# A change to a kernel

A Trainium2 kernel in raw Bass. Each change is traced through the code before it is run; then its result is given, and at the end why.

## The inputs

From the reference program:

~~~python
D_MODEL = 1024
BATCH = 1
SEQ = 256
DEPTH = 2
HEAD_DIM = 64
ROPE_THETA = 10000.0
RMS_EPS = 1e-6
QBLK = 128
NEG_INF = -1e30
GRID_W = 64
NA_HEADS = 8
NA_ROWS = 8
NA_COLS = 16
NA_WIDTH = NA_HEADS * HEAD_DIM
MLA_HEADS = 8
MLA_Q_RANK = 256
MLA_KV_RANK = 128
MLA_NOPE = 64
MLA_ROPE = 32
MLA_V = 64
DIL_PAIRS = ((128, 1), (512, 4), (2048, 16))
DIL_GROUPS = len(DIL_PAIRS)
DIL_HEADS = D_MODEL // HEAD_DIM
D_FF = 4 * D_MODEL
N_EVEN = (DEPTH + 1) // 2
N_ODD = DEPTH // 2
EVEN_IN = 3 * NA_WIDTH + MLA_Q_RANK + MLA_KV_RANK + MLA_ROPE
EVEN_MIX = NA_WIDTH + MLA_HEADS * MLA_V
ODD_IN = DIL_GROUPS * 3 * DIL_HEADS * HEAD_DIM
ODD_MIX = DIL_HEADS * HEAD_DIM
DEPTH_2 = 1
LRU_WIDTH = 512
LRU_HEADS = 8
LRU_HEAD_DIM = LRU_WIDTH // LRU_HEADS
LRU_CONV = 4
LRU_C = 8.0
MOBA_HEADS = 8
MOBA_HEAD_DIM = 64
MOBA_WIDTH = MOBA_HEADS * MOBA_HEAD_DIM
MOBA_BLOCK = 256
MOBA_TOPK = 3
MOBA_Q_CHUNK = 16
MEM_LEN = 256
XATTN_HEADS = 4
XATTN_HEAD_DIM = 128
N_BRANCH = 3
FFN_CONV = 3
def setup_inputs(seed=0):
    out = dict(first_inputs(seed))
    for name, value in second_inputs(seed + 1).items():
        if name != "x":
            out[name + "_2"] = value
    return out
def setup_inputs(seed=0):
    import zlib
    import numpy as np
    out = dict(_drawn_inputs(seed))
    spreads = {}
    factors = {'ev_q_norm': 4.441,
     'ev_kv_norm': 2.824,
     'mix_norm_gain_2': 3.376,
     'lru_b_a_2': 30.812,
     'lru_b_x_2': 8.0,
     'mem_norm_gain_2': 8.0,
     'ffn_norm_gain_2': 4.158,
     'ffn_conv_b_2': 5.937,
     'final_norm_gain_2': 8.071,
     'lru_conv_b_2': 3.485}
    for name, (base, spread) in spreads.items():
        noise = np.random.default_rng([zlib.crc32(name.encode()), seed]).standard_normal(out[name].shape)
        drawn = base * np.exp(spread * noise) if base else spread * noise
        out[name] = __import__('jax').numpy.asarray(drawn.astype(out[name].dtype))
    for name, factor in factors.items():
        out[name] = (out[name] * factor).astype(out[name].dtype)
    return out
~~~

## The kernel

This version passes the check below. Parts that the changes do not touch are left out, as marked.

~~~python
import numpy as np
import concourse.bass as bass
from concourse import mybir
from contextlib import ExitStack
F32 = mybir.dt.float32
F32R = mybir.dt.float32r
ALU = mybir.AluOpType
ACT = mybir.ActivationFunctionType
AX = mybir.AxisListType
P = 128
S = 256
D = 1024
EPS = 1e-6
NEG = -1e30
RAW = 5
PARTS = 3
VECS = [("mix0", 8), ("mix1", 8), ("mlp0", 8), ("mlp1", 8), ("fin1", 8), ("mixb", 8), ("memg", 8),
# ... lines 18 to 65 left out
class Engine:
    def __init__(self, sem):
        self.sem, self.count, self.queue, self.seen = sem, 0, [], {}
    def wait(self, *marks):
        for mark in marks:
# ... lines 71 to 73 left out
            if self.seen.get(sem.name, 0) < value:
                self.seen[sem.name] = value
                self.queue.append(lambda e, s=sem, v=value: e.wait_ge(s, v))
    def do(self, fn, *marks, mark=True):
        self.wait(*marks)
        if not mark:
            self.queue.append(fn)
            return None
        self.count += 1
        self.queue.append(lambda e, f=fn: f(e).then_inc(self.sem, 1))
        return (self.sem, self.count)
    def last(self):
        return (self.sem, self.count)
# ... lines 87 to 89 left out
class Loader:
# ... lines 91 to 93 left out
    def load(self, sem, out, in_, *marks):
        self.engine.wait(*marks)
        n = self.counts[sem.name] = self.counts.get(sem.name, 0) + 16
        self.engine.queue.append(lambda e: e.dma_start(out, in_).then_inc(sem, 16))
        return (sem, n)
class Split:
# ... lines 100 to 105 stand in the diff
        plan.append((name, w[k0:k0 + kc * P, c0:c0 + cols].rearrange("(c p) n -> p c n", p=P), kc, cols, split))
    we, wo, w2 = A["ev_w_in"][0], A["od_w_in"][0], A["w_in_2"][0]
    def heads(j):
        for n, c in (("q", 0), ("k", 512), ("v", 1024)):
            add("a" + n, we, 0, 8, c + 256 * j, 256)
    heads(0)
    add("cq", we, 0, 8, 1536, 256)
    add("ckv", we, 0, 8, 1792, 160)
# ... lines 114 to 124 stand in the diff
                add(name, w, 8 * k * P, 8, 256 * j, 256)
    def mlp(layer):
# ... lines 127 to 151 stand in the diff
    down("fd", A["w_ffn_down_2"][0], 24)
    return plan
def build(nc, A, out):
    with ExitStack() as ctx:
# ... lines 156 to 160 left out
        vat, nvec = columns(VECS)
# ... lines 162 to 168 left out
        XT = sb("XT", [P, 8, S])
        XH, XL = sb("XH", [P, 8, S], F32R), sb("XL", [P, 8, S], F32R)
        OH, OL = sb("OH", [P, 8, S], F32R), sb("OL", [P, 8, S], F32R)
        with nc.sbuf_tensor("BIG", [P, 16384], F32) as BIG:
            pass
        HH, HL = sb("HH", [P, 8192], F32R), sb("HL", [P, 8192], F32R)
# ... lines 175 to 179 left out
        TB = [sb(f"TB{i}", [P, 512]) for i in range(2)]
# ... lines 181 to 187 left out
        V = sb("V", [P, nvec])
        FV = sb("FV", [P, nfvec])
        lru = sb("lru", [P, 40])
        GG = sb("GG", [P, 8])
        ps = [ctx.enter_context(nc.psum_tensor(f"ps{i}", [P, 512], F32)) for i in range(8)]
        s_pe, s_act, s_dve, s_pool = sem("s_pe"), sem("s_act"), sem("s_dve"), sem("s_pool")
        s_raw = [sem(f"s_raw{i}") for i in range(RAW)]
# ... lines 195 to 199 left out
        bank_free, bank_at = [None] * 8, [0]
        def bank():
            i = bank_at[0] % 8
            bank_at[0] += 1
            free, bank_free[i] = bank_free[i], "held"
            assert free != "held"
            return i, free
# ... lines 207 to 211 left out
        def copy(e, out, in_, *marks, scale=None):
            if e is act:
                return act.do(lambda x: x.activation(out, in_, ACT.Copy, scale=1.0 if scale is None else scale), *marks)
            if scale is not None:
                return e.do(lambda x: x.tensor_scalar(out, in_, scale, None, ALU.mult), *marks)
            return e.do(lambda x: x.tensor_copy(out, in_), *marks)
        def tt(e, out, a, b, op, *marks):
            return e.do(lambda x: x.tensor_tensor(out, a, b, op), *marks)
        def stt(out, a, s, b, op0, op1, *marks):
            return dve.do(lambda x: x.scalar_tensor_tensor(out=out, in0=a, scalar=s, in1=b, op0=op0, op1=op1), *marks)
        def ts(e, out, a, s1, s2, op0, op1, *marks):
            if s2 is None:
                return e.do(lambda x: x.tensor_scalar(out, a, s1, None, op0), *marks)
            return e.do(lambda x: x.tensor_scalar(out, a, s1, s2, op0, op1), *marks)
        def fn(out, in_, f, *marks, **kw):
            return act.do(lambda e: e.activation(out, in_, f, **kw), *marks)
        def recip(out, in_, *marks):
            return dve.do(lambda e: e.reciprocal(out, in_), *marks)
        def f32(ap):
            return ap.bitcast(F32)
        def pair(ap):
            return ap.rearrange("p (m t) -> p m t", m=2)
        def twice(r):
            return r.unsqueeze(1).broadcast_to([P, 2, S])
        def big(at, n, *shape):
            v = BIG[:, at:at + n]
            return v.rearrange("p (a b) -> p a b", a=shape[0]) if shape else v
        def part(t, at, n):
            return t[:, at:at + n * S].rearrange("p (a b) -> p a b", a=n)
# ... lines 241 to 247 stand in the diff
            if n >= len(plan):
                return
# ... lines 250 to 256 stand in the diff
            k = parts_at[0] % PARTS
# ... lines 258 to 267 stand in the diff
            taken[0] += 1
            while len(slabs) < min(n + 3, len(plan)):
                prepare()
            assert slabs[n][0] == name, (slabs[n][0], name)
            return slabs[n][1:]
        def product(out, l, r, flag, *marks, first=True, last=True):
            pe.wait(*marks)
            n = len(l)
            for c in range(n):
                for k, (a, b) in enumerate(((0, 0), (1, 0), (0, 1))):
                    end = k == 2 and c == n - 1
                    done = mm(out, l[c][a], r[c][b], first and k == 0 and c == 0, last and end,
                              l[c][2 + a], r[c][2 + b], mark=(flag and end))
            return done
        def operand(x, cols=None):
            n = len(x.hi)
            sl = (lambda v: v) if cols is None else (lambda v: v[:, cols[0]:cols[1]])
            return [(sl(x.hi[c]), sl(x.lo[c]), x.mh[c], x.ml[c]) for c in range(n)]
        def features(name, x):
            hi, lo, mh, ml, k = take(name)
            b, free = bank()
            for m in range(2):
                w = [(hi[:, c, m * P:m * P + P], lo[:, c, m * P:m * P + P], mh, ml) for c in range(len(x.hi))]
                done = product(ps[b][:, m * S:m * S + S], w, operand(x), m == 1, free)
            release(k, done)
            return b, done
        def tokens(name, x):
            hi, lo, mh, ml, k = take(name)
# ... lines 296 to 306 left out
            def add(self, x, *marks, scale=None):
                w = x.shape[1] * S
                first, self.at = self.at == 0, self.at + x.shape[1]
                to = self.acc if first else SQ[:, 2, :]
                tv = to[:, 0:w].rearrange("p (m t) -> p m t", t=S)
                free = self.free if first else sq_free[0]
                if scale is None:
                    m = fn(tv, x, ACT.Square, free, *marks)
                else:
                    for c in range(x.shape[1]):
                        m = fn(tv[:, c, :], x[:, c, :], ACT.Square, free, *marks, scale=scale[c])
                if not first:
                    m = sq_free[0] = tt(dve, self.acc[:, 0:w], self.acc[:, 0:w], to[:, 0:w], ALU.add, m, self.mark)
                self.mark, self.w = m, w
# ... lines 321 to 347 left out
        def gain(name, c):
            return V[:, vat[name] + c:vat[name] + c + 1]
        def gained(x, src, c, g, *marks, dilated=False):
            if dilated:
                for t in range(2):
                    v = src.rearrange("p (n a t) -> p t a n", a=8, t=2)[:, t]
                    h = x.hi[c][:, t * P:t * P + P].rearrange("p (a n) -> p a n", a=8)
                    l = x.lo[c][:, t * P:t * P + P].rearrange("p (a n) -> p a n", a=8)
                    x.mh[c] = copy(act, h, v, *marks, scale=g)
                    x.ml[c] = stt(l, v, g, f32(h), ALU.mult, ALU.subtract, x.mh[c], *marks)
                return
            x.mh[c] = copy(act, x.hi[c], src, *marks, scale=g)
            x.ml[c] = stt(x.lo[c], src, g, f32(x.hi[c]), ALU.mult, ALU.subtract, x.mh[c], *marks)
# ... lines 361 to 369 left out
        def stage_a(u):
# ... lines 371 to 377 left out
            for k, (lo, hi) in enumerate(u.parts):
                nm = st[:, k:k + 1]
                if u.bias is not None:
# ... lines 381 to 384 left out
                    src, sgn = sn, -1.0
                else:
                    m = dve.do(lambda e, lo=lo, hi=hi, nm=nm: e.tensor_reduce(
                        nm, ps[b][:, lo:hi], AX.X, ALU.max, negate=True), done, st_free[u.slot])
                    src, sgn = ps[b], 1.0
# ... lines 390 to 410 left out
        def stage_d(u):
# ... lines 412 to 423 left out
            x.mh[c] = copy(act, h, v, done)
            x.ml[c] = bank_free[b] = tt(dve, l, v, f32(h), ALU.subtract, x.mh[c])
        def turned(v):
            return v.rearrange("p (r c) -> p r c", c=64)[:, :, ::-1]
        def attend(us, fill=()):
            fill, n = list(fill), len(us)
            for s in range(max(n + 3, len(fill))):
# ... lines 431 to 444 stand in the diff
        c_x = [dma_sp.load(s_x, xrow[:, t, :], A["x"][0, t * P:(t + 1) * P, :]) for t in range(2)][-1]
        def vec(k, row, src):
            row -= 0 if k else 16
            return dma_act.load(s_vec, rows_[row:row + src.shape[0], k, :], src)
        def r128(ap, pattern):
            return ap.rearrange(pattern, p=P)
        for nm, src in (("fin1", A["norm_final"]), ("mixb", A["mix_norm_gain_2"][0]),
                        ("memg", A["mem_norm_gain_2"][0]), ("ffng", A["ffn_norm_gain_2"][0]),
                        ("fin2", A["final_norm_gain_2"]), ("qn", A["ev_q_norm"][0]), ("kvn", A["ev_kv_norm"][0]),
                        ("cb", A["lru_conv_b_2"][0]), ("lam", A["lru_lambda_2"][0])):
            vec(0, vat[nm], r128(src, "(c p) -> c p"))
# ... lines 456 to 466 left out
        NB = BIG[:, 12288:16384].rearrange("p (t h i k) -> p t h i k", t=2, h=8, i=4)
        rpb = A["ev_rpb"]
        for r in range(4):
            dst = NB[64 * (r % 2):64 * (r % 2) + 64, r // 2]
            for h in range(8):
                src = bass.AP(rpb.tensor, rpb.offset + h * 465 + (7 - r) * 31 - 48, [[1, 64], [31, 4], [1, 64]])
                c_bias = dma_pool.load(s_bias, dst[:, h], src)
        k_ones = dve.do(lambda e: e.memset(ones[:, :], 1.0))
        b, free = bank()
        done = turn(ps[b][:, 0:16], rows_[0:16, 2, :], c_mix, c_id, free, mark=True)
        k_mix = bank_free[b] = copy(dve, V[:, 0:16], ps[b][:, 0:16], done)
        def turn_in(src, here, c2):
            b, free = bank()
            for c in range(2):
                for t in range(2):
                    cc = 2 * c2 + c
                    done = turn(ps[b][:, c * S + t * P:c * S + t * P + P], src[t][:, cc * P:(cc + 1) * P],
                                here, c_id, free, mark=(c == 1 and t == 1))
            return b, done
        X = Split(chunks(XH), chunks(XL))
        O = Split(chunks(OH), chunks(OL))
        n0 = Norm(0)
        for c2 in range(4):
# ... lines 490 to 500 left out
        qpw = big(10752, 512).rearrange("p (c h d) -> p c h d", c=2, h=8)
# ... lines 502 to 505 left out
        def first_slab(j, n):
            b, done = (tokens if n == "v" else features)("a" + n, X)
            if not root0:
                root0["r"], root0["c"], root0["m"] = n0.root(cols=True)
            r, m_r = root0["r"], root0["m"]
            if n == "q":
                for m in range(2):
                    k = stt(QA[:, 2 * j + m, :].rearrange("p (r c) -> p r c", c=64), turned(ps[b][:, m * S:m * S + S]), 0.125,
                            turned(r), ALU.mult, ALU.mult, done, m_r)
            elif n == "k":
                k = tt(dve, KA[:, 2 * j:2 * j + 2, :], pair(ps[b][:, :]), twice(r), ALU.mult, done, m_r)
            else:
                for t in range(2):
                    k = copy(act, VA[:, t, 256 * j:256 * j + 256], ps[b][:, t * S:t * S + S], done, m_r,
                             scale=root0["c"][:, t:t + 1])
            bank_free[b] = root0[(j, n)] = k
        lat = {}
        def latent_q():
# ... lines 524 to 527 left out
        def latent_kv():
            hi, lo, mh, ml, k = take("ckv")
            kw = []
            for w, dst, mk in ((hi, OWH, mh), (lo, OWL, ml)):
# ... lines 532 to 538 left out
                kw.append((o, m))
            b, free = bank()
            w = [(hi[:, c, 0:P], lo[:, c, 0:P], mh, ml) for c in range(8)]
            done = product(ps[b][:, 0:S], w, operand(X), True, free)
            k_ck = bank_free[b] = tt(dve, CK[:, 0, :], ps[b][:, 0:S], root0["r"], ALU.mult, done)
            r1, _, m_r1 = lat["nq"].root()
            for c in range(2):
                lat["cq"] = stt(CQ[:, c, :], CQ[:, c, :], gain("qn", c), r1, ALU.mult, ALU.mult, m_r1, k_vec)
# ... lines 547 to 560 stand in the diff
            a2 = tt(dve, KR, t[:, 0:S], t[:, S:512], ALU.add, a2)
            lat["kr"] = tt(dve, KR, KR, root0["r"], ALU.mult, a2)
            r2, _, m_r2 = lat["nk"].root()
            lat["ck"] = stt(CK[:, 0, :], CK[:, 0, :], gain("kvn", 0), r2, ALU.mult, ALU.mult, m_r2, k_vec)
        def mla_q():
            view, i, here = take("uq")
            wv = view.rearrange("p c (h d) -> p c h d", h=8)
# ... lines 568 to 574 stand in the diff
                    h = 4 * j + 2 * m
                    for c in range(2):
                        done = mm(ps[b][:, m * S:(m + 1) * S], qnw[:, c, h:h + 2, :].rearrange("p h d -> p (h d)"),
                                  CQ[:, c, :], c == 0, c == 1, w2, free, lat["cq"], mark=(m == 1 and c == 1))
                lat["qn"] = bank_free[b] = copy(act, QN[:, 2 * j:2 * j + 2, :], pair(ps[b][:, :]), done, scale=96.0 ** -0.5)
            for j in range(2):
                b, free = bank()
                for m in range(2):
                    for c in range(2):
                        l = (qrw if m == 0 else qpw)[:, c, 4 * j:4 * j + 4, :].rearrange("p h d -> p (h d)")
# ... lines 585 to 589 left out
        def mla_kv():
            view, i, here = take("ukv")
            wv = view[:, 0, :].rearrange("p (h d) -> p h d", h=8)
            w3 = pool.do(lambda e: e.tensor_copy(knw, wv[:, :, 0:64]), here)
            for j in range(2):
                b, free = bank()
                for m in range(2):
                    h = 4 * j + 2 * m
                    done = mm(ps[b][:, m * S:(m + 1) * S], knw[:, h:h + 2, :].rearrange("p h d -> p (h d)"),
                              CK[:, 0, :], True, True, w3, here, free, lat["ck"], mark=(m == 1))
                lat["kn"] = bank_free[b] = copy(act, KN[:, 2 * j:2 * j + 2, :], pair(ps[b][:, :]), done)
            for t in range(2):
# ... lines 602 to 608 stand in the diff
                mem_marks["n"].free = lat["ck"]
            b, done = turn_in(mrow, c_mem, c2)
            v = pair(ps[b][:, :])
            for c in (2 * c2, 2 * c2 + 1):
                M.mh[c] = copy(act, M.hi[c], v[:, c % 2, :], done, lat["vm"], lat["qr"], k_vec, scale=gain("memg", c))
            for c in (2 * c2, 2 * c2 + 1):
                M.ml[c] = stt(M.lo[c], v[:, c % 2, :], gain("memg", c), f32(M.hi[c]), ALU.mult, ALU.subtract, M.mh[2 * c2 + 1])
            mem_marks["n"].add(v, M.ml[2 * c2 + 1])
            bank_free[b] = mem_marks["n"].mark
# ... lines 618 to 621 left out
        first_slab(0, "q")
        for k, dst, n in ((0, V[:, 16:nvec], nvec - 16), (1, FV[:, :], nfvec)):
            b, free = bank()
            done = turn(ps[b][:, 0:n], rows_[0:n, k, :], c_vec, c_id, free, mark=True)
# ... lines 626 to 631 stand in the diff
            return [(v(kt), (kt * S, kt * S + S), (0, S), kt == 0, kt == 1) for kt in range(2)]
        def na_unit(h):
            p0 = 64 * (h % 2)
            q, k = QA[p0:p0 + 64, h // 2, :], KA[p0:p0 + 64, h // 2, :]
            score = [((t * S, t * S + S), q[:, t * P:(t + 1) * P], k, True, True) for t in range(2)]
            def bias(lo, hi):
                at = 12288 + 2048 * (lo // S) + S * h
                return BIG[:, at:at + S]
            return Unit(score, HALVES, (bias, k_nb), TURN4, both(lambda kt: VA[:, kt, 64 * h:64 * h + 64]),
                        (p0, 64, O, h // 2, (0, S)), [root0[(h // 4, n)] for n in "qkv"], turned=True)
# ... lines 642 to 649 left out
        def mem_slab(j):
            if j < 2:
                b, done = features("mem", M)
                if j == 0:
                    mem_marks["r"] = mem_marks["n"].root(cols=True)
                r, rc, m = mem_marks["r"]
                mem_marks["k"] = bank_free[b] = tt(dve, MK[:, 2 * j:2 * j + 2, :], pair(ps[b][:, :]), twice(r), ALU.mult, done, m)
            else:
                b, done = tokens("mem", M)
                r, rc, m = mem_marks["r"]
                for t in range(2):
                    at = 256 * (j - 2)
# ... lines 662 to 687 stand in the diff
                (b0, f0), (b1, f1) = bank(), bank()
                for s in range(n):
                    hi, lo, mh, ml, k = take(name)
                    r = operand(x)[8 * s:8 * s + 8]
                    for m, b, f in ((0, b0, f0), (1, b1, f1)):
                        w = [(hi[:, c, m * P:m * P + P], lo[:, c, m * P:m * P + P], mh, ml) for c in range(8)]
                        done = product(ps[b][:, 0:S], w, r, True, f, first=(s == 0), last=(s == n - 1))
                    release(k, done)
                for m, b in ((0, b0), (1, b1)):
                    o, t = XT[:, 2 * j + m, :], TA[m][:, 0:S]
# ... lines 698 to 701 left out
        def mlp(norm, nxt):
            for j in range(16):
                b, done = features("w1", X)
                if j == 0:
                    r, _, mr = norm.root()
                    r2 = tt(dve, r, r, r, ALU.mult, mr)
                a, z = TA[j % 2][:, :], TB[j % 2][:, :]
                m = bank_free[b] = fn(a, ps[b][:, :], ACT.Relu, done, H.ml[2 * j - 3] if j > 1 else None)
                m = tt(dve, z, a, a, ALU.mult, m)
                h, l = (t[:, 512 * j:512 * j + 512] for t in (HH, HL))
                mh = copy(act, h, z, m)
                ml = tt(dve, l, z, f32(h), ALU.subtract, mh)
# ... lines 714 to 721 stand in the diff
        dmask, ropef, RP = big(13824, 1024), big(14848, 512), big(15360, 512)
        pe_wide = pe.last()
        c_odd = dma_act.load(s_odd, dmask, A["c_dmask"], pe_wide)
        c_odd = dma_act.load(s_odd, ropef, A["c_ropef"], pe_wide)
# ... lines 726 to 730 left out
        def odd_slab(hb, g, which):
            dst = QKV[hb % 3][3 * g + which]
# ... lines 733 to 758 left out
        def odd_unit(hb, j, t):
            par, r0, h = hb % 3, 64 * (j % 2), 4 * hb + j
            score, values = [], []
            for g, (at, k0, n) in enumerate([(0, 0, 256), (256, t * P, 128), (384, t * P, 128)]):
                q, k = (pair(QKV[par][3 * g + w])[r0:r0 + 64, j // 2, :] for w in range(2))
                score.append(((at, at + n), q[:, t * P:(t + 1) * P], k[:, k0:k0 + n], True, True))
            vv = [pair(QKV[par][3 * g + 2]) for g in range(3)]
            for n, v in enumerate([vv[0][:, 0], vv[0][:, 1], vv[1][:, t], vv[2][:, t]]):
                values.append((v[:, 64 * j:64 * j + 64], (n * P, n * P + P), (0, P), n == 0, n == 3))
            marks = [ready[(hb, g, w)] for g in range(3) for w in range(3)]
# ... lines 769 to 794 stand in the diff
            for c in (2 * j, 2 * j + 1):
                gained(X, XT[:, c, :], c, GG[:, c:c + 1], m, k_gg)
            x = XT[:, 2 * j:2 * j + 2, :]
            n4.add(x, m)
            n5.add(x, m, scale=[gain("fin1", 2 * j), gain("fin1", 2 * j + 1)])
        mlp(n3, follow_both)
        XA, GA = big(0, 1024, 4), big(1024, 1024, 4)
        QB, KB, VB = big(2048, 1024, 4), big(3072, 1024, 4), big(4096, 1024, 2)
        QX, GT = big(5120, 1024, 4), big(6144, 6144, 24)
        XC, AR, UI, UM = (big(12288 + 1024 * n, 1024, 4) for n in range(4))
        pe_wide = pe.last()
        wab = SN[:, 0, :].rearrange("p (n c j) -> p n c j", n=2, c=4)
        for n, nm in enumerate(("lru_w_a_2", "lru_w_x_2")):
# ... lines 808 to 836 stand in the diff
            ra, rb = RS[:, 1, 0:w5], RS[:, 0, 0:w5]
            a = bank_free[b5] = tt(dve, rb, ps[b5][:, 0:w5], ra, ALU.mult, d5, m4)
            a = tt(dve, rb, rb, ra, ALU.mult, a)
            a = ts(dve, rb, rb, 1.0 / D, EPS, ALU.mult, ALU.add, a)
            a = fn(rb, rb, ACT.Sqrt, a)
            a = recip(rb, rb, a)
            return r4, m4, rb[:, 0:S], rb[:, S:S + 2], tt(dve, rb, rb, ra, ALU.mult, a)
        def conv(c):
            def w(k):
                return V[:, vat["cw"] + 4 * k + c:vat["cw"] + 4 * k + c + 1]
# ... lines 847 to 854 left out
        def lru_gate(n):
            dst, bl = ((AR, "ba"), (UI, "bx"))[n]
            for j in range(2):
                b, free = bank()
                for m in range(2):
                    c = 2 * j + m
                    for a in range(2):
                        p = slice(64 * a, 64 * a + 64)
                        done = mm(ps[b][p, m * S:(m + 1) * S], wab[p, n, c, :], XC[p, c, :], True, True, k_xc[c], c_lw, free,
                                  mark=(m == 1 and a == 1))
                for m in range(2):
                    c = 2 * j + m
                    lr["s", n] = fn(dst[:, c, :], ps[b][:, m * S:(m + 1) * S], ACT.Sigmoid, done, k_vec, pe_wide,
                                    bias=gain(bl, c))
# ... lines 869 to 875 stand in the diff
        def lru_ratio(c):
            v, w = UM[:, 2 * c:2 * c + 2, :], pair(TA[c][:, :])
            a = ts(dve, w, v, 1.0, None, ALU.add, None, lr["t"])
            a = recip(w, w, a)
            lr["m"] = tt(dve, v, v, w, ALU.mult, a)
        def lru_root():
            lr["m"] = fn(UM, UM, ACT.Sqrt, lr["m"], scale=2.0)
        def lru_input():
            a = tt(dve, UI, UI, XC, ALU.mult, lr["s", 1])
            lr["u"] = tt(dve, UI, UI, UM, ALU.mult, a, lr["m"])
# ... lines 886 to 889 left out
        def lru_gelu():
# ... lines 891 to 893 left out
        def lru_out():
            lr["y"] = tt(dve, XC, UM, GA, ALU.mult, lr["h"], lr["g"])
        def lru_high():
            Y.mh = [copy(act, YH, XC, lr["y"])] * 4
        def lru_low():
# ... lines 899 to 902 left out
        for n in range(12):
# ... lines 904 to 912 left out
            else:
                j = (n - 4) // 4
                which = (n - 4) % 4
                if which == 2:
                    for t in range(2):
                        k_v = copy(act, VB[:, t, 256 * j:256 * j + 256], ps[b][:, t * S:t * S + S], done, m_r, pe_wide,
                                   scale=Rc[:, t:t + 1])
                    bank_free[b] = k_v
                else:
                    dst, by = ((QB, 0.125), (KB, 1.0), None, (QX, 128.0 ** -0.5))[which]
# ... lines 923 to 942 left out
        def xa_unit(h):
            score = [(HALVES[t], QX[:, h, t * P:(t + 1) * P], MK[:, h, :], True, True) for t in range(2)]
            return Unit(score, HALVES, None, TURN4, both(lambda kt: MV[:, kt, 128 * h:128 * h + 128]),
                        (0, 128, O, 4 + h, (0, S)), (k_x, mem_marks["k"], mem_marks["v"]))
        gate_marks = []
        def gate_slab(j):
            b, done = features("gate", X)
            gate_marks.append(scaled(GT[:, 2 * j:2 * j + 2, :], b, done, R, m_r))
        us = [lambda h=h: moba_unit(h) for h in range(8)] + [lambda h=h: xa_unit(h) for h in range(4)]
        gates = []
# ... lines 953 to 1005 stand in the diff
        gv = [SN[:, n, :] for n in range(2)]
        y_free, ffn = [None] * 2, {}
        def ffn_conv(j, b, done):
            y, s0 = pair(TA[j % 2][:, :]), pair(gv[j % 2])
            a = bank_free[b] = tt(dve, s0, pair(ps[b][:, :]), twice(r6), ALU.mult, done, m6, pe_att)
            for m in range(2):
                c = 2 * j + m
                a1 = ts(dve, y[:, m, :], s0[:, m, :], fcol("fcw", 48 + c), fcol("fcb", c), ALU.mult, ALU.add, a, y_free[j % 2])
# ... lines 1014 to 1023 left out
        def ffn_high(j):
# ... lines 1025 to 1028 left out
            mh = copy(act, HH[:, 512 * j:512 * j + 512], z, m, pe_att)
# ... lines 1030 to 1033 left out
        for j in range(12):
            b, done = features("fg", X)
            if j == 0:
                r6, _, m6 = n6.root()
# ... lines 1038 to 1052 left out
        _, r7, m7 = n7.root(cols=True)
        for t in range(2):
            for q in range(2):
# ... lines 1056 to 1059 left out
                a = bank_free[b] = copy(act if q else dve, orow[:, t, 512 * q:512 * q + 512], ps[b][:, :], done, m7, pe_wide,
                                        scale=r7[:, t:t + 1])
# ... lines 1062 to 1066 left out
        def _(e):
            sp.run(e)
        @block.gpsimd
        def _(e):
            pool.run(e)
        @block.scalar
        def _(e):
            act.run(e)
        @block.vector
        def _(e):
            dve.run(e)
        @block.tensor
        def _(e):
# ... lines 1080 to 1101 left out
~~~

## The check

Each version is built for the chip and then run in the instruction-level simulator with its race detector on. The run must end, and the outputs must be finite and agree with the reference within bounds. A version can fail by a data race, a semaphore race, a deadlock, NaN or inf, wrong values, a read of memory that it has not written, or a refusal by the build. The simulator fills memory that was never written with NaN and refuses most reads of bytes that still belong to an earlier tile. The race detector takes semaphore waits and drains, with what follows from them, as order. Queue order serves between TensorE's matmuls and transposes, except in the row-tile case below; on another engine it does not order a compute instruction's write after an earlier compute instruction's read, whatever the distance. It also counts as data races, when nothing orders them, two engines on one PSUM bank and 32-partition quadrant, reads included; two matmuls from different row tiles of one tiling mode into one bank and quadrant; and two Pool instructions in which different Q7 cores both read or both write the same 16 partitions, the cores being counted from each operand's start partition. A wait on an engine's compute instruction covers its earlier compute instructions. Most reads of SBUF or PSUM bytes last written under another tensor's name are refused, padding included.

## Change 1, to the kernel above

~~~diff
--- before.py
+++ after.py
@@ -100,6 +100,8 @@
     def __init__(self, hi, lo):
         self.hi, self.lo = hi, lo
         self.mh, self.ml = [None] * len(hi), [None] * len(lo)
+BLEND = ([("gate", j) for j in range(8)] + [("branch", 0), ("gate", 8), ("branch", 1), ("gate", 9), ("branch", 2), ("gate", 10),
+                                            ("gate", 11), ("branch", 3), ("branch", 4), ("branch", 5)])
 def weight_plan(A):
     plan = []
     def add(name, w, k0, kc, c0, cols, split=True):
@@ -114,11 +116,14 @@
     heads(1)
     add("uq", A["ev_w_uq"][0], 0, 2, 0, 768, False)
     add("ukv", A["ev_w_ukv"][0], 0, 1, 0, 1024, False)
+    def rows(name, w, k):
+        add(name, w, 2 * k * P, 2, 0, 1024)
     for j in range(4):
-        add("mem", A["w_mem_kv_2"][0], 0, 8, 256 * j, 256)
-    def square(name, w):
-        for j in range(4):
-            add(name, w, 0, 8, 256 * j, 256)
+        rows("ev_o", A["ev_w_o"][0], j)
+        if j < 3:
+            add("mem", A["w_mem_kv_2"][0], 0, 8, 256 * j, 256)
+        if j == 2:
+            add("mem", A["w_mem_kv_2"][0], 0, 8, 768, 256)
     def down(name, w, n):
         for j in range(4):
             for k in range(n // 8):
@@ -127,25 +132,26 @@
         for j in range(16):
             add("w1", A["mlp_w1"][layer], 0, 8, 256 * j, 256)
         down("w2", A["mlp_w2"][layer], 32)
-    square("ev_o", A["ev_w_o"][0])
     mlp(0)
     for hb in range(4):
         for g in range(3):
             for n in range(3):
                 add("odd", wo, 0, 8, ((3 * g + n) * 16 + 4 * hb) * 64, 256)
-    square("od_o", A["od_w_o"][0])
+    for k in range(4):
+        rows("od_o", A["od_w_o"][0], k)
     mlp(1)
     for c in (0, 256, 512, 768):
         add("in2", w2, 0, 8, c, 256)
     for j in range(2):
         for c in (1024, 1536, 2048, 2560):
             add("in2", w2, 0, 8, c + 256 * j, 256)
-    for j in range(12):
-        add("gate", w2, 0, 8, 3072 + 256 * j, 256)
-    for n in range(3):
-        for half in range(2):
-            add("branch", A["w_branch_2"][0][n], 0, 4, 512 * half, 512)
-    square("out2", A["w_out_2"][0])
+    for kind, j in BLEND:
+        if kind == "gate":
+            add("gate", w2, 0, 8, 3072 + 256 * j, 256)
+        else:
+            add("branch", A["w_branch_2"][0][j // 2], 0, 4, 512 * (j % 2), 512)
+    for k in range(4):
+        rows("out2", A["w_out_2"][0], k)
     for j in range(12):
         add("fg", A["w_ffn_gate_2"][0], 0, 8, 256 * j, 256)
         add("fu", A["w_ffn_up_2"][0], 0, 8, 256 * j, 256)
@@ -241,7 +247,7 @@
         def chunks(t, n=8):
             return [t[:, c, :] for c in range(n)]
         plan = weight_plan(A)
-        raw_free, part_free = [None] * RAW, [None] * PARTS
+        raw_free, part_free = [()] * RAW, [()] * PARTS
         slabs, taken, parts_at = [], [0], [0]
         def prepare():
             n = len(slabs)
@@ -250,7 +256,7 @@
             name, src, kc, cols, split = plan[n]
             i = n % RAW
             view = raw[i][:, 0:kc * cols].rearrange("p (c n) -> p c n", c=kc)
-            here = dma_sp.load(s_raw[i], view, src, raw_free[i])
+            here = dma_sp.load(s_raw[i], view, src, *raw_free[i])
             if not split:
                 slabs.append((name, view, i, here))
                 return
@@ -258,10 +264,10 @@
             parts_at[0] += 1
             hi = whi[k][:, 0:kc * cols].rearrange("p (c n) -> p c n", c=kc)
             lo = wlo[i][:, 0:kc * cols].rearrange("p (c n) -> p c n", c=kc)
-            mh = copy(act, hi, view, here, part_free[k])
+            mh = copy(act, hi, view, here, *part_free[k])
             ml = tt(dve, lo, view, f32(hi), ALU.subtract, mh, here)
             slabs.append((name, hi, lo, mh, ml, (k, i)))
-        def release(k, done):
+        def release(k, *done):
             part_free[k[0]] = raw_free[k[1]] = done
         def take(name):
             n = taken[0]
@@ -431,14 +437,14 @@
                 if s < n:
                     us[s] = us[s]()
                     stage_a(us[s])
-                for f in fill[s] if s < len(fill) else ():
-                    f()
                 if 0 <= s - 1 < n:
                     stage_b(us[s - 1])
                 if 0 <= s - 2 < n:
                     stage_c(us[s - 2])
                 if 0 <= s - 3 < n:
                     stage_d(us[s - 3])
+                for f in fill[s] if s < len(fill) else ():
+                    f()
         xrow = big(0, 2048, 2)
         c_id = dma_sp.load(s_id, ident[:, :], A["c_ident"])
         c_mix = dma_sp.load(s_mix, rows_[0:16, 2, :], A["norm_mix"].rearrange("l (c p) -> (l c) p", p=P))
@@ -547,14 +553,14 @@
             lat["nk"] = Norm(1, 1)
             lat["nk"].free = lat["cq"]
             lat["nk"].add(CK, k_ck)
-            lat["w"] = kw, k
+            lat["w"] = kw
+            release(k, done, m)
         def rotary_key():
-            kw, k = lat["w"]
+            kw = lat["w"]
             b, free = bank()
             for s in range(2):
                 w = [tuple(o[:, c, s].rearrange("p r d -> p (r d)") for o, _ in kw) + (kw[0][1], kw[1][1]) for c in range(8)]
                 done = product(ps[b][:, s * S:s * S + S], w, operand(X), s == 1, free)
-            release(k, done)
             t = TA[1]
             a1 = tt(dve, t[:, 0:S], ps[b][:, 0:S], roper[:, 0:256], ALU.mult, done, c_cst)
             a2 = bank_free[b] = tt(dve, t[:, S:512], ps[b][:, S:512], roper[:, 256:512], ALU.mult, done)
@@ -568,7 +574,8 @@
             pool.do(lambda e: e.tensor_copy(qnw, wv[:, :, :, 0:64]), here)
             pool.do(lambda e: e.tensor_copy(qrw, wv[:, :, :, 64:96]))
             pool.do(lambda e: e.tensor_copy(qpw[:, :, :, 0:16], wv[:, :, :, 80:96]))
-            w2 = raw_free[i] = pool.do(lambda e: e.tensor_copy(qpw[:, :, :, 16:32], wv[:, :, :, 64:80]))
+            w2 = pool.do(lambda e: e.tensor_copy(qpw[:, :, :, 16:32], wv[:, :, :, 64:80]))
+            raw_free[i] = (w2,)
             for j in range(2):
                 b, free = bank()
                 for m in range(2):
@@ -602,7 +609,7 @@
                 b, free = bank()
                 done = mm(ps[b][:, :], CK[:, 0, t * P:(t + 1) * P], wv[:, :, 64:128], True, True, free, mark=True)
                 lat["vm"] = bank_free[b] = copy(act, VM[:, t, :], ps[b][:, :], done)
-            raw_free[i] = done
+            raw_free[i] = (done,)
         def memory_in(c2):
             if c2 == 0:
                 mem_marks["n"] = Norm(1)
@@ -626,6 +633,33 @@
             k_vec = bank_free[b] = copy(dve, dst, ps[b][:, 0:n], done)
         first_slab(0, "k")
         first_slab(0, "v")
+        def follow(j, norm, name, m, dilated=False):
+            if name is not None:
+                for c in (2 * j, 2 * j + 1):
+                    gained(X, XT[:, c, :], c, gain(name, c), m, k_vec, dilated=dilated)
+            norm.add(XT[:, 2 * j:2 * j + 2, :], m)
+        def project(name, x, k, nxt=None, place=None):
+            hi, lo, wmh, wml, key = take(name)
+            for j in range(4):
+                b, free = bank()
+                for m in range(2):
+                    col = (2 * j + m) * P
+                    w = [(hi[:, c, col:col + P], lo[:, c, col:col + P], wmh, wml) for c in range(2)]
+                    done = product(ps[b][:, m * S:(m + 1) * S], w, operand(x)[2 * k:2 * k + 2], m == 1, free)
+                if place is None:
+                    o = XT[:, 2 * j:2 * j + 2, :]
+                    m = tt(dve, o, o, pair(ps[b][:, :]), ALU.add, done)
+                else:
+                    for c in range(2):
+                        o = natural(XT[:, 2 * j + c, :])
+                        i = ps[b][:, c * S:(c + 1) * S].rearrange("p (t a n) -> p t a n", t=2, a=8)
+                        m = tt(dve, o, o, i, ALU.add, done)
+                bank_free[b] = m
+                if nxt is not None:
+                    nxt(j, m)
+            release(key, done)
+        def natural(x):
+            return x.rearrange("p (n a t) -> p t a n", a=8, t=2)
         TURN4 = [(kt * S + t * P, t * S + kt * P) for kt in range(2) for t in range(2)]
         HALVES = [(0, S), (S, 2 * S)]
         def both(v):
@@ -662,26 +696,17 @@
                     m = copy(act, MV[:, t, at:at + 256], ps[b][:, t * S:t * S + S], done, m, scale=rc[:, t:t + 1])
                 mem_marks["v"] = bank_free[b] = m
         us = [lambda h=h: na_unit(h) for h in range(8)] + [lambda h=h: mla_unit(h) for h in range(8)]
+        n1 = Norm(0)
         fill = [[] for _ in range(19)]
-        for f, s in ((latent_q, 0), (latent_kv, 1), (rotary_key, 2), (lambda: first_slab(1, "q"), 2),
-                     (lambda: first_slab(1, "k"), 3), (lambda: first_slab(1, "v"), 3), (mla_q, 5), (mla_kv, 6)):
+        for f, s in ((latent_q, 0), (latent_kv, 1), (lambda: first_slab(1, "q"), 2), (rotary_key, 2),
+                     (lambda: first_slab(1, "k"), 3), (lambda: first_slab(1, "v"), 3), (mla_q, 4), (mla_kv, 5),
+                     (lambda: project("ev_o", O, 0), 6), (lambda: memory_in(0), 7), (lambda: memory_in(1), 7),
+                     (lambda: memory_in(2), 8), (lambda: memory_in(3), 8), (lambda: mem_slab(0), 9),
+                     (lambda: project("ev_o", O, 1), 10), (lambda: mem_slab(1), 12), (lambda: project("ev_o", O, 2), 14),
+                     (lambda: mem_slab(2), 15), (lambda: mem_slab(3), 17),
+                     (lambda: project("ev_o", O, 3, lambda j, m: follow(j, n1, "mlp0", m)), 18)):
             fill[s].append(f)
-        for c2 in range(4):
-            fill[8 + c2 // 2].append(lambda c2=c2: memory_in(c2))
-        for j, s in enumerate((11, 13, 15, 17)):
-            fill[s].append(lambda j=j: mem_slab(j))
         attend(us, fill)
-        def follow(j, norm, name, m, dilated=False):
-            if name is not None:
-                for c in (2 * j, 2 * j + 1):
-                    gained(X, XT[:, c, :], c, gain(name, c), m, k_vec, dilated=dilated)
-            norm.add(XT[:, 2 * j:2 * j + 2, :], m)
-        def project(name, x, nxt):
-            for j in range(4):
-                b, done = features(name, x)
-                o = XT[:, 2 * j:2 * j + 2, :]
-                m = bank_free[b] = tt(dve, o, o, pair(ps[b][:, :]), ALU.add, done)
-                nxt(j, m)
         def down(name, x, factor, mark, nxt):
             n = len(x.hi) // 8
             for j in range(4):
@@ -714,8 +739,6 @@
                 for c in (2 * j, 2 * j + 1):
                     H.mh[c], H.ml[c] = mh, ml
             down("w2", H, r, r2, nxt)
-        n1 = Norm(0)
-        project("ev_o", O, lambda j, m: follow(j, n1, "mlp0", m))
         n2 = Norm(1)
         mlp(n1, lambda j, m: follow(j, n2, "mix1", m, dilated=True))
         QKV = [[big(4608 * par + 512 * n, 512) for n in range(9)] for par in range(3)]
@@ -769,26 +792,42 @@
             return Unit(score, [(0, 512)], (lambda lo, hi: dmask[:, 512 * t:512 * t + 512], c_odd),
                         [(n * P, n * P) for n in range(4)], values,
                         (r0, 64, O, h // 2, (t * P, t * P + P)), marks, scale=0.125)
+        L = [lru[:, 4 * n:4 * n + 4] for n in range(10)]
+        lam = V[:, vat["lam"]:vat["lam"] + 4]
+        lr = {}
+        def decay():
+            a = ts(dve, L[0], lam, -1.0, None, ALU.mult, None, k_vec)
+            a = tt(dve, L[0], L[0], lam, ALU.min, a)
+            a = fn(L[1], L[0], ACT.Exp, a)
+            a = ts(dve, L[2], L[1], 2.0, None, ALU.add, None, a)
+            a = recip(L[2], L[2], a)
+            a = tt(dve, L[2], L[1], L[2], ALU.mult, a)
+            a = tt(dve, L[3], L[2], L[2], ALU.mult, a)
+            a = ts(dve, L[4], L[3], 1.0 / 17, 1.0 / 15, ALU.mult, ALU.add, a)
+            for k in (13, 11, 9, 7, 5, 3, 1):
+                a = tt(dve, L[4], L[4], L[3], ALU.mult, a)
+                a = ts(dve, L[4], L[4], 1.0 / k, None, ALU.add, None, a)
+            a = tt(dve, L[4], L[4], L[2], ALU.mult, a)
+            a = ts(dve, L[4], L[4], 2.0, None, ALU.mult, None, a)
+            a = ts(dve, L[5], lam, -1.0, 0.0, ALU.mult, ALU.max, a)
+            a = tt(dve, L[5], L[5], L[4], ALU.add, a)
+            a = ts(dve, L[6], L[5], 8.0, None, ALU.mult, None, a)
+            lr["rate"] = ts(dve, L[7], L[5], -8.0, None, ALU.mult, None, a)
         order = [(g, w) for g in range(3) for w in range(3)]
         for g, w in order:
             odd_slab(0, g, w)
+        odd_slab(1, *order[0])
         us = [lambda hb=hb, j=j, t=t: odd_unit(hb, j, t) for hb in range(4) for j in range(4) for t in range(2)]
-        fill = [[] for _ in range(32)]
+        n3 = Norm(0)
+        fill = [[] for _ in range(35)]
         for hb in range(3):
-            for (g, w), s in zip(order, (0, 1, 1, 2, 3, 3, 4, 5, 6)):
+            for (g, w), s in zip(order[hb == 0:], ((1, 1, 2, 3, 4, 5, 6, 6) if hb == 0 else (0, 1, 1, 2, 3, 4, 5, 6, 6))):
                 fill[8 * hb + s].append(lambda g=g, w=w, hb=hb: odd_slab(hb + 1, g, w))
+        for k, s in enumerate((24, 26, 29)):
+            fill[s].append(lambda k=k: project("od_o", O, k, place=natural))
+        fill[7].append(decay)
+        fill[34].append(lambda: project("od_o", O, 3, lambda j, m: follow(j, n3, "mlp1", m), place=natural))
         attend(us, fill)
-        def natural(x):
-            return x.rearrange("p (n a t) -> p t a n", a=8, t=2)
-        n3 = Norm(0)
-        for j in range(4):
-            b, done = features("od_o", O)
-            for c in range(2):
-                o = natural(XT[:, 2 * j + c, :])
-                i = ps[b][:, c * S:(c + 1) * S].rearrange("p (t a n) -> p t a n", t=2, a=8)
-                m = tt(dve, o, o, i, ALU.add, done)
-            bank_free[b] = m
-            follow(j, n3, "mlp1", m)
         k_gg = tt(dve, GG[:, :], V[:, vat["fin1"]:vat["fin1"] + 8], V[:, vat["mixb"]:vat["mixb"] + 8], ALU.mult, k_vec)
         n4, n5 = Norm(1), Norm(0)
         def follow_both(j, m):
@@ -808,29 +847,10 @@
             wv = A[nm][0].rearrange("(c a) i j -> a i c j", a=2)
             for a in range(2):
                 c_lw = dma_pool.load(s_lw, wab[64 * a:64 * a + 64, n, :, :], wv[a], pe_wide)
-        L = [lru[:, 4 * n:4 * n + 4] for n in range(10)]
-        lam = V[:, vat["lam"]:vat["lam"] + 4]
-        a = ts(dve, L[0], lam, -1.0, None, ALU.mult, None, k_vec)
-        a = tt(dve, L[0], L[0], lam, ALU.min, a)
-        a = fn(L[1], L[0], ACT.Exp, a)
-        a = ts(dve, L[2], L[1], 2.0, None, ALU.add, None, a)
-        a = recip(L[2], L[2], a)
-        a = tt(dve, L[2], L[1], L[2], ALU.mult, a)
-        a = tt(dve, L[3], L[2], L[2], ALU.mult, a)
-        a = ts(dve, L[4], L[3], 1.0 / 17, 1.0 / 15, ALU.mult, ALU.add, a)
-        for k in (13, 11, 9, 7, 5, 3, 1):
-            a = tt(dve, L[4], L[4], L[3], ALU.mult, a)
-            a = ts(dve, L[4], L[4], 1.0 / k, None, ALU.add, None, a)
-        a = tt(dve, L[4], L[4], L[2], ALU.mult, a)
-        a = ts(dve, L[4], L[4], 2.0, None, ALU.mult, None, a)
-        a = ts(dve, L[5], lam, -1.0, 0.0, ALU.mult, ALU.max, a)
-        a = tt(dve, L[5], L[5], L[4], ALU.add, a)
-        a = ts(dve, L[6], L[5], 8.0, None, ALU.mult, None, a)
-        k_rate = ts(dve, L[7], L[5], -8.0, None, ALU.mult, None, a)
         def scaled(dst, b, done, r, mark, by=1.0):
             m = bank_free[b] = stt(dst, pair(ps[b][:, :]), by, twice(r), ALU.mult, ALU.mult, done, mark, pe_wide)
             return m
-        k_xc, lr = [], {}
+        k_xc = []
         def factors():
             r4, _, m4 = n4.root(cols=True)
             b5, d5, w5 = n5.sums(cols=True)
@@ -869,7 +889,7 @@
                 bank_free[b] = lr["s", n]
         def lru_tanh():
             for c in range(4):
-                lr["t"] = fn(UM[:, c, :], AR[:, c, :], ACT.Tanh, lr["s", 1], k_rate, scale=L[6][:, c:c + 1])
+                lr["t"] = fn(UM[:, c, :], AR[:, c, :], ACT.Tanh, lr["s", 1], lr["rate"], scale=L[6][:, c:c + 1])
         def lru_exp():
             for c in range(4):
                 lr["a"] = fn(AR[:, c, :], AR[:, c, :], ACT.Exp, lr["t"], scale=L[7][:, c:c + 1])
@@ -953,53 +973,58 @@
         def open_gates(n):
             v = GT[:, 8 * n:8 * n + 8, :]
             gates.append(fn(v, v, ACT.Sigmoid, gate_marks[4 * n + 3]))
-        fill = [[] for _ in range(15)]
-        for j, s in enumerate((0, 1, 2, 3, 4, 5, 7, 8, 9, 11, 13, 14)):
-            fill[s].append(lambda j=j: gate_slab(j))
-        for f, s in ((lru_gelu, 1), (lru_out, 2), (lru_high, 3), (lru_low, 4), (lambda: open_gates(0), 6),
-                     (lambda: open_gates(1), 10)):
-            fill[s].append(f)
-        attend(us, fill)
         ys = [Y, Split(O.hi[0:4], O.lo[0:4]), Split(O.hi[4:8], O.lo[4:8])]
         for n in (1, 2):
             ys[n].mh, ys[n].ml = O.mh[4 * n - 4:4 * n], O.ml[4 * n - 4:4 * n]
-        MG = big(2048, 2048, 8)
+        MG = big(14336, 2048, 8)
         GH, GL = part(HH, 4096, 8), part(HL, 4096, 8)
         G = Split(chunks(GH), chunks(GL))
         mg = [None] * 4
         tb_at, tb_free = [0], [None] * 2
+        def branch_slab(n, half):
+            x = ys[n]
+            if n:
+                x.mh, x.ml = O.mh[4 * n - 4:4 * n], O.ml[4 * n - 4:4 * n]
+            hi, lo, wmh, wml, k = take("branch")
+            for j in range(2):
+                b, free = bank()
+                for m in range(2):
+                    col = (2 * j + m) * P
+                    w = [(hi[:, c, col:col + P], lo[:, c, col:col + P], wmh, wml) for c in range(4)]
+                    done = product(ps[b][:, m * S:(m + 1) * S], w, operand(x), m == 1, free)
+                q = 2 * half + j
+                dst = MG[:, 2 * q:2 * q + 2, :]
+                g = GT[:, 8 * n + 2 * q:8 * n + 2 * q + 2, :]
+                if n == 0:
+                    mg[q] = bank_free[b] = tt(dve, dst, pair(ps[b][:, :]), g, ALU.mult, done, gates[n], lr["y"])
+                    continue
+                t = tb_at[0] % 2
+                tb_at[0] += 1
+                m = bank_free[b] = tt(dve, pair(TB[t][:, :]), pair(ps[b][:, :]), g, ALU.mult, done, gates[n], tb_free[t])
+                mg[q] = tb_free[t] = tt(dve, dst, dst, pair(TB[t][:, :]), ALU.add, m, mg[q])
+                if n == 2:
+                    h, l = GH[:, 2 * q:2 * q + 2, :], GL[:, 2 * q:2 * q + 2, :]
+                    mh = copy(act, h, dst, mg[q], pe.last())
+                    ml = tt(dve, l, dst, f32(h), ALU.subtract, mh)
+                    for c in (2 * q, 2 * q + 1):
+                        G.mh[c], G.ml[c] = mh, ml
+            release(k, done)
+        fill = [[] for _ in range(15)]
+        for (kind, j), s in zip(BLEND, (-1, 0, 1, 2, 3, 4, 5, 6, 7, 8, 9, 10, 11, 12, 13, 13, 14, 14)):
+            if s < 0:
+                gate_slab(j)
+            elif kind == "gate":
+                fill[s].append(lambda j=j: gate_slab(j))
+            else:
+                fill[s].append(lambda j=j: branch_slab(j // 2, j % 2))
+        for f, s in ((lru_gelu, 1), (lru_out, 2), (lru_high, 3), (lru_low, 4), (lambda: open_gates(0), 5),
+                     (lambda: open_gates(1), 9), (lambda: open_gates(2), 13)):
+            fill[s].append(f)
+        attend(us, fill)
         pe_att = pe.last()
-        for n in range(3):
-            for half in range(2):
-                x = ys[n]
-                hi, lo, wmh, wml, k = take("branch")
-                if (n, half) == (0, 1):
-                    open_gates(2)
-                for j in range(2):
-                    b, free = bank()
-                    for m in range(2):
-                        col = (2 * j + m) * P
-                        w = [(hi[:, c, col:col + P], lo[:, c, col:col + P], wmh, wml) for c in range(4)]
-                        done = product(ps[b][:, m * S:(m + 1) * S], w, operand(x), m == 1, free)
-                    q = 2 * half + j
-                    dst = MG[:, 2 * q:2 * q + 2, :]
-                    g = GT[:, 8 * n + 2 * q:8 * n + 2 * q + 2, :]
-                    if n == 0:
-                        mg[q] = bank_free[b] = tt(dve, dst, pair(ps[b][:, :]), g, ALU.mult, done, gates[n], pe_att)
-                        continue
-                    t = tb_at[0] % 2
-                    tb_at[0] += 1
-                    m = bank_free[b] = tt(dve, pair(TB[t][:, :]), pair(ps[b][:, :]), g, ALU.mult, done, gates[n], tb_free[t])
-                    mg[q] = tb_free[t] = tt(dve, dst, dst, pair(TB[t][:, :]), ALU.add, m, mg[q])
-                    if n == 2:
-                        h, l = GH[:, 2 * q:2 * q + 2, :], GL[:, 2 * q:2 * q + 2, :]
-                        mh = copy(act, h, dst, mg[q], pe_att)
-                        ml = tt(dve, l, dst, f32(h), ALU.subtract, mh)
-                        for c in (2 * q, 2 * q + 1):
-                            G.mh[c], G.ml[c] = mh, ml
-                release(k, done)
         n6 = Norm(0)
-        project("out2", G, lambda j, m: follow(j, n6, "ffng", m))
+        for k in range(4):
+            project("out2", G, k, (lambda j, m: follow(j, n6, "ffng", m)) if k == 3 else None)
         def fcol(name, c):
             return FV[:, fat[name] + c:fat[name] + c + 1]
         F = Split(chunks(part(HH, 0, 24), 24), chunks(part(HL, 0, 24), 24))
~~~

### Trace

1. Hunks in order.
- `BLEND` orders the gate and branch slabs.
- The plan interleaves `ev_o` row slabs [P,2,1024] with `mem`; `od_o` and `out2` become row slabs.
- `raw_free` and `part_free` hold tuples; `release` takes several marks.
- `attend` runs `fill[s]` after stage_d.
- `ckv` is released in `latent_kv` with `done, m`; the release in `rotary_key` goes.
- `follow`, a new `project` (adds two chunks of O into XT, four banks per call) and `natural` move up.
- New fill slots for layer 0; `n1` is created before `attend`.
- `decay` moves into odd `fill[7]`; `odd_slab(1, 0, 0)` runs before `attend`; `od_o` projections at 24, 26, 29, 34.
- `MG` moves to `big(14336, 2048)`; `branch_slab` runs inside the third `attend`; four `out2` calls.

2. Does `take` order match the plan in layer 0? Plan: aq, ak, av, cq, ckv, aq, ak, av, uq, ukv, ev_o0, mem0, ev_o1, mem1, ev_o2, mem2, mem3, ev_o3. Fill: cq(0), ckv(1), aq(2), ak and av(3), uq(4), ukv(5), ev_o(6), mem(9), ev_o(10), mem(12), ev_o(14), mem(15), mem(17), ev_o(18). The names agree. A row slab is 2·1024 = 2048 elements, equal to 8·256.

3. Are O chunks complete when projected? Unit u ends in stage_d at s = u+3, before `fill[s]`. Projection k reads chunks 2k and 2k+1, written by units 4k..4k+3, finished at s = 4k+6 = 6, 10, 14, 18. These equal the slots. Each chunk has two writers, and `x.mh[c]`, `x.ml[c]` hold the later marks on ACT and DVE, which cover the earlier ones.

4. Are units built after their inputs? `na_unit(4)` is built at s=4 and needs `root0[(1, n)]`, set in `fill[2]` and `fill[3]`. `mla_unit(0)` is built at s=8, after slots 4 and 5.

5. Can the ring be reused before release? `take(n)` prepares up to slab n+2, whose part slot (PARTS=3) belonged to slab n-1, away from the unsplit `uq` and `ukv`. `take("aq")` in `fill[2]` (n=5) prepares slab 7, which reuses the part of `ckv` (slab 4), released in `fill[1]`. The mark `m` at `release(k, done, m)` comes from the loop over (hi, OWH), (lo, OWL), since `kw.append((o, m))` is the last printed use. It is the second pass's mark; whether it covers the first pass depends on lines 532 to 538, which are left out. The write of `hi` by ACT needs that cover.

6. Is each read-modify-write of XT ordered? `tt(dve, o, o, pair(ps[b]), ALU.add, done)` waits only on `done`. The Trainium skill, "VectorE: DVE Perf Modes", warns that a same-engine read-after-write needs a semaphore, so a chain must reach DVE. The chain: `prepare` issues `ml = tt(dve, lo, ...)` for slab n at `take(n-2)`, and `product` waits `l[c][2 + a]`, so `done` follows that `ml`. It also follows `x.ml[c]` and the bank's `free` mark. A wait on a DVE instruction covers earlier DVE ones.

7. Layer 0. Projection 1 at s=10 waits on `O.ml[3]` from stage_d at s=10, a DVE instruction later than the adds of s=6. The same holds at 14 and 18. The first adds at s=6 follow `O.ml[1]`, a DVE mark; the earlier ACT readers of XT in lines 490 to 500 precede ACT instructions that `O.mh` covers.

8. Odd layer. Unit index is 8hb+2j+t; chunk h//2 = 2hb+j//2. Projection k needs block hb=k, finished at s = 8k+10 = 10, 18, 26, 34; slots 24, 26, 29, 34 suffice. All odd slabs are taken by s=22, so names agree. Projection 1 at s=26 waits on `O.ml[2..3]` from s≤18, older than the adds at s=24. Its weight `ml` was prepared at the take of the last odd slab, also older. That leaves `free`. Projection 0 takes banks B..B+3 at the end of s=24. Steps 25 and 26 each run stage_a, stage_c (turns) and a value product. If that is three `bank()` calls a step, six banks pass (B+4..B+9), and projection 1 takes B+10..B+13. Moreover TensorE runs in order: stage_a at s=26 reuses B+7 or B+8, and stage waits on DVE marks from s=25 (the bias reduce, reciprocals) are taken by TensorE before projection 1's matmuls. A DVE mark issued at s=25 follows all adds of s=24, so `done` covers them. The stage bodies are left out; the chain ACT exp after the DVE maximum, then the turn on PE, is printed only in part (`m = dve.do(... tensor_reduce ...)`).

9. `out2`: four calls back to back, no stage between. Let slab numbers be a..a+3. Call 0 uses banks B..B+3, call 1 uses B+4..B+7, call 2 uses B..B+3 again.
- `take(a)` prepares a+2; its `ml` is issued before call 0's adds. Slab a+1's `ml` was issued at `take(a-1)`, in the last `branch_slab`.
- Call 0 issues adds A0..A3 on XT chunk pairs, each waiting on its own `done`.
- Call 1's matmuls wait on `wmh`, `wml` of slab a+1, `G.mh[2..3]`, `G.ml[2..3]` and `free` of B+4..B+7. All were issued before A0: those banks were last freed inside `branch_slab(2, ·)`.

10. Does `take(a+1)` close it? It prepares slab a+3 between A3 and call 1's adds: `mh = copy(act, hi, view, here, *part_free[k])` waits on call 0's last `done`, a PE mark; `ml` on DVE waits on `mh` and `here`. Neither includes a DVE mark at or after A0. So DVE reaches call 1's add for j=0 having waited only on PE, ACT and DMA marks that do not follow A0. ACT in that span waits on nothing from DVE later than `mg[q]`, and `nxt` is None for k<3. The add of call 1 reads and writes `XT[:, 0:2, :]`, which A0 read and wrote, with no semaphore between. The check states that queue order on another engine does not order a write after an earlier read, whatever the distance. This pair is unordered on every schedule. Calls 2 and 3 are closed in part: call 2's bank B has `free` = A0, but call 1's add on the same chunks is later than A0..A3; slab a+2's `ml` is older still. Call 2 against call 1 is open too.

11. Remaining places. `decay` writes `lru` only, chained by `a`. BLEND has 18 entries and 18 slots. `branch_slab(1, 0)` at s=13 needs O chunks 0..3, finished at s=10; `branch_slab(2, ·)` at s=14 needs xa units, finished at s=14. `open_gates(1)` at s=9 needs `gate_marks[7]`, set at s=6; `open_gates(0)` at s=5 needs index 3. `open_gates(2)` is appended after `branch 3` in slot 13 and before slot 14, as needed. `MG` overlays `UI` and `UM`; the first write waits `lr["y"]`, the DVE reader of `UM`, later than the readers of `UI`.

12. Weighing. No build assertion fails in the traced take order. Earlier doubts (steps 5 and 8) rest on lines left out and appear closed. The unordered DVE accesses to XT between consecutive `out2` projections follow from printed lines and hold on every schedule, so the race detector is expected to report them.

Verdict before the run: it fails with a data race (chance of passing: 10 in 100).

### Result

The version failed with a data race.

~~~text
RaceCondition: Single-core race (core 0)
READ(XT) without proper synchronization with prior op WRITE(XT) which is DVE instruction #979, but this READ is only synchronized with DVE instructions through #976.
Prior Instruction I-3906 : DVE TensorTensor wait:S[s_pe]>=436 out=[dt.float32@XT_set:[[2048, 128], [1, 512]]] in=[dt.float32@XT_set:[[2048, 128], [1, 512]], dt.float32@ps1_set:[[512, 128], [1, 512]]] op=AluOpType.add  update:S[s_dve]++1
Current Instruction I-3917 : DVE TensorTensor wait:S[s_pe]>=440 out=[dt.float32@XT_set:[[2048, 128], [1, 512]]] in=[dt.float32@XT_set:[[2048, 128], [1, 512]], dt.float32@ps5_set:[[512, 128], [1, 512]]] op=AluOpType.add  update:S[s_dve]++1
~~~

## Trying a fix

Steps 9 and 10 found it. XT write #979 fits A0, from `ps1` after `s_pe` 436; the `ps5` add, after 440, is call 1's for the same `j`. #976 fits the last `mg[q]`, likely known through ACT. `project` must carry each pair's DVE mark, covering every call.

~~~diff
--- before.py
+++ after.py
@@ -639,4 +639,5 @@
                     gained(X, XT[:, c, :], c, gain(name, c), m, k_vec, dilated=dilated)
             norm.add(XT[:, 2 * j:2 * j + 2, :], m)
+        xt_at = [None] * 4
         def project(name, x, k, nxt=None, place=None):
             hi, lo, wmh, wml, key = take(name)
@@ -649,11 +650,11 @@
                 if place is None:
                     o = XT[:, 2 * j:2 * j + 2, :]
-                    m = tt(dve, o, o, pair(ps[b][:, :]), ALU.add, done)
+                    m = tt(dve, o, o, pair(ps[b][:, :]), ALU.add, done, xt_at[j])
                 else:
                     for c in range(2):
                         o = natural(XT[:, 2 * j + c, :])
                         i = ps[b][:, c * S:(c + 1) * S].rearrange("p (t a n) -> p t a n", t=2, a=8)
-                        m = tt(dve, o, o, i, ALU.add, done)
-                bank_free[b] = m
+                        m = tt(dve, o, o, i, ALU.add, done, xt_at[j])
+                bank_free[b] = xt_at[j] = m
                 if nxt is not None:
                     nxt(j, m)
~~~

Each add now waits for the previous projection's add on the same chunk pair, in the plain and the `natural` form, so `ev_o`, `od_o` and `out2` are all chained. The marks belong to instructions issued earlier, so no cycle arises, and no memory is added. The run stopped inside `out2`; a fault in the FFN or the final output could still show. That is the main risk. Chance of passing: 84 in 100.

The patched version passed the check.

The run confirms that chaining the adds through `xt_at` clears the report, and the check reports no second fault; the patched version was not run on a chip. The patch cures the fault and gives up no part of the change. The hunk for the `natural` adds is not proven alone. The forecast's "Each add now waits" fails for the first `ev_o` projection, whose marks are `None`. Placing the pair in `out2` rests partly on left-out lines.

## Why change 1 failed

The rule comes from the check's text, the message and the Trainium skill, "VectorE: DVE Perf Modes": a read after a write on VectorE needs a wait or an explicit drain. In the passing kernel the same add ran once per chunk pair and projection.

That page also measured one intervening DVE instruction removing the stale read; here three adds and `ml` intervene, so likely only the checker objects.

The trace in hindsight. Steps 9 and 10 decided it. Step 10 cited the write-after-read rule; the message reports a read after a write.

Step 10 is right that call 2 against call 1 is open: call 2's `free` marks are A0..A3, all older than call 1's adds. Call 3 is closed only in part: its `free` marks are call 1's adds, so its add for j=0 is open against call 2's, while for j=1..3 the wait on `m` in `follow` covers call 2's adds. Step 11 is false at "`branch_slab(1, 0)` at s=13": that call runs at s=11 and `branch_slab(1, 1)` at s=13; both come after s=10, so the conclusion stands.

Steps 5, 7 and 8 rested on left-out lines. The pass of the patched version settles, for the checker, step 5 and the first `ev_o` adds of step 7, whose `xt_at[j]` is `None`. `xt_at[j]` covers the later adds of step 7 and the adds of step 8, so the pass does not settle whether those were ordered without it; if the reported pair is in `out2`, the failing run passed those earlier adds without a report.

To carry over. When a VectorE instruction reads bytes that an earlier VectorE instruction wrote, as when a projection is split into several calls that each add into the same SBUF tile, check that it waits on the mark of that write or of a later VectorE instruction, directly or through a chain. Look first at calls issued back to back, where the weight and bank marks are all older than the previous add.
